# A change to a kernel

A Trainium2 kernel in raw Bass for eight cores. Each change is traced through the code before it is run; then its result is given, and at the end why.

## The inputs

From the reference program:

~~~python
D_MODEL = 1024
BATCH = 1
SEQ = 512
DEPTH = 1
MEM_LEN = 256
EPS = 1e-6
M_HEADS = 4
M_INNER = 2 * D_MODEL
M_HD = M_INNER // M_HEADS
M_CONV = 4
M_CHUNK = 128
A_HEADS = 8
A_QK = D_MODEL // 16
A_V = 2 * A_QK
A_WIDTH = A_HEADS * A_V
Q_BLOCK = 128
X_HEADS = 4
X_HD = D_MODEL // X_HEADS
X_WIDTH = X_HEADS * X_HD
REL_BUCKETS = 32
REL_MAX_DIST = 128
D_FF = 2816
N_BRANCH = 3
IN_SIZES = [M_INNER, M_INNER, M_HEADS, M_HEADS,
            A_HEADS * 2 * A_QK, A_HEADS * 2 * A_QK, A_WIDTH,
            X_WIDTH, N_BRANCH * D_MODEL]
IN_WIDTH = sum(IN_SIZES)
IN_SPLITS = [int(s) for s in np.cumsum(IN_SIZES)[:-1]]
kernel_name = 'hybrid_mlstm_diffattn_xattn_block'
~~~

The reference program's inputs, by name, type and shape, before any split over the cores:

~~~text
x: float32 [1, 512, 1024]
mem: float32 [1, 256, 1024]
positions: int32 [512]
rel_bias: float32 [32, 8]
ffn1_norm: float32 [1, 1024]
ffn1_w_gu: float32 [1, 1024, 5632]
ffn1_w_down: float32 [1, 2816, 1024]
mix_norm: float32 [1, 1024]
mem_norm: float32 [1, 1024]
w_in: float32 [1, 1024, 11272]
b_if: float32 [1, 8]
b_gate: float32 [1, 3072]
m_conv_w: float32 [1, 4, 2048]
m_conv_b: float32 [1, 2048]
m_wq: float32 [1, 4, 512, 512]
m_wk: float32 [1, 4, 512, 512]
m_wv: float32 [1, 4, 512, 512]
m_head_norm: float32 [1, 2048]
a_lam_q1: float32 [1, 64]
a_lam_k1: float32 [1, 64]
a_lam_q2: float32 [1, 64]
a_lam_k2: float32 [1, 64]
a_head_norm: float32 [1, 1024]
w_mem_kv: float32 [1, 1024, 2048]
w_branch_m: float32 [1, 2048, 1024]
w_branch_a: float32 [1, 1024, 1024]
w_branch_x: float32 [1, 1024, 1024]
w_out: float32 [1, 1024, 1024]
ffn2_norm: float32 [1, 1024]
ffn2_w_gu: float32 [1, 1024, 5632]
ffn2_w_down: float32 [1, 2816, 1024]
final_norm: float32 [1024]
~~~

## The kernel

This version passes the check below. Parts that the changes do not touch are left out, as marked.

~~~python
from contextlib import ExitStack
import numpy as np
import concourse.bass as bass
from concourse import mybir
F32 = mybir.dt.float32
F32R = mybir.dt.float32r
BF16 = mybir.dt.bfloat16
I32 = mybir.dt.int32
ALU = mybir.AluOpType
ACT = mybir.ActivationFunctionType
AX = mybir.AxisListType
CORES = 8
P = 128
S = 512
Q = S // CORES
OWN = slice(S - Q, S)
D = 1024
KD = D // P
NT = S // P
F = 2816
KF = F // P
COLS = 256
EPS = 1e-6
KB = 1024
MEM = 256
MT = MEM // P
M_HEADS = 4
M_INNER = 2 * D
M_HD = M_INNER // M_HEADS
MK = M_HD // P
XM = M_HEADS * MK
A_HEADS = 8
A_QK = 64
X_HEADS = 4
X_HD = D // X_HEADS
BUCKETS = 32
LAM_INIT = 0.2
M_SCALE = M_HD ** -0.5
A_SCALE = A_QK ** -0.5
X_SCALE = X_HD ** -0.5
HIDE = -1e30
KEYS4 = S // 4
QSTEP = 16
BSTEPS = Q // QSTEP
HALF = D // 2
C_XM, C_O, C_IF = 0, M_INNER, 2 * M_INNER
C_QA = C_IF + 2 * M_HEADS
C_KA, C_VA, C_QX, C_G = C_QA + D, C_QA + 2 * D, C_QA + 3 * D, C_QA + 4 * D
F_ROW = 32
GU = F // COLS
PARTS = ((0, 4), (4, 8), (8, GU))
LAST = len(PARTS) - 1
AHEAD = 2
HI_SLOTS = 3
def fill_blocks(h):
    if h + 1 < M_HEADS:
        return ("xm", 2 * (h + 1)), ("xm", 2 * (h + 1) + 1)
    return (("va", 0), ("va", 1)) if h + 1 == M_HEADS else (("va", 2), ("va", 3))
def next_fill(h):
    return fill_blocks(h + 1)[0] if h + 1 < M_HEADS else ("va", 2)
def fill_shape(name):
    return name, ("w_xm" if name[0] == "xm" else "w_va"), name[1], KD, COLS, True
def side_blocks(h):
    if h < 3:
        return [(("g", h, c), "w_g", 4 * h + c, 2, D, False) for c in range(4)]
    return [(("qa", c), "w_qa", c, 2, D, False) for c in range(4)]
def weight_blocks():
    order = []
    def split(name, tensor, index, kts=KD, cols=COLS):
        order.append((name, tensor, index, kts, cols, True))
    def plain(name, tensor, index, kts, cols):
        order.append((name, tensor, index, kts, cols, False))
    split(("gate1", 0), "gu1", 0)
# ... lines 74 to 98 left out
        order.extend(side_blocks(h))
        order.append(fill_shape(f1))
    plain(("wv", M_HEADS - 1), "wv", M_HEADS - 1, MK, M_HD)
    for name in fill_blocks(M_HEADS):
        order.append(fill_shape(name))
    for c in range(4):
        split(("ka", c), "w_ka", c)
        for b in range(2):
            plain(("bm", 2 * c + b), "w_bm", 2 * c + b, 2, D)
    for name in ("bx", "ba", "out"):
        for c in range(4):
            plain((name, c), f"w_{name}", c, 2, D)
    for i in range(GU + 2):
        if i < GU:
            for kh in range(2):
                plain(("gu2", i, kh), "gu2", 2 * i + kh, 4, 2 * COLS)
# ... lines 115 to 117 left out
BLOCKS = weight_blocks()
NUMBER = {b[0]: n for n, b in enumerate(BLOCKS)}
SPLIT = [n for n, b in enumerate(BLOCKS) if b[5]]
SPLIT_NO = {n: i for i, n in enumerate(SPLIT)}
HALVED = [b[0] for b in BLOCKS if b[0][0] in ("down1", "xm", "va", "ka")]
HALF_NO = {name: i for i, name in enumerate(HALVED)}
SLOTS = ([(144 + 8 * i, None) for i in range(4)] + [(136, ("up1", 3))]
         + [(120, ("xm", 2)), (128, ("xm", 2))]
         + [(16 + 8 * i, ("ka", 3)) for i in range(4)] + [(176 + 8 * i, ("ka", 3)) for i in range(3)]
         + [(48, ("bx", 3)), (56, ("bx", 3))])
def ring():
    held = [-1 if gate is None else NUMBER[gate] for _, gate in SLOTS]
    loads = [0] * len(SLOTS)
    out = []
    for n in range(len(BLOCKS)):
        slot = min((s for s in range(len(SLOTS)) if held[s] < n), key=lambda s: held[s])
        loads[slot] += 1
        out.append((slot, loads[slot], held[slot]))
        held[slot] = n
    return out
RING = ring()
TURNS = ["qx"]
# ... lines 140 to 142 left out
TURN = {n: i for i, n in enumerate(TURNS)}
ROWS = [n for n in TURNS if n[0] != "y"]
ROW = {n: i for i, n in enumerate(ROWS)}
PAR = {}
# ... lines 147 to 151 left out
PAR_COLS = _col
C_IDENT, C_FOLD, C_MASK = 0, P, 2 * P
CONST_COLS = 2 * P + Q
def build(nc, t):
    with ExitStack() as ctx:
        build_in(nc, t, ctx)
def build_in(nc, t, ctx):
    def sem(name):
        return ctx.enter_context(nc.semaphore(name))
    base = -(-nc.sbuf_base // 64) * 64
    def at(name, kb, shape, dtype=F32):
        return nc.alloc_sbuf_tensor_at(name, shape, dtype, offset=base + int(kb * KB))
    xT = at("xT", 0, [P, KD, S])
    h_hl = at("h_hl", 16, [P, 2, KD, S], F32R)
# ... lines 166 to 205 left out
    g_sig = at("g_sig", 0, [P, 3, HALF])
    ym = at("ym", 6, [P, XM, Q])
    q_x = at("q_x", 10, [P, KD, Q])
    yx = at("yx", 12, [P, KD, Q])
# ... lines 210 to 229 left out
    pv_f = at("pv_f", 103, [P, MK, Q])
    qa_bd = at("qa_bd", 104, [P, A_HEADS, P])
    o_f = at("o_f", 108, [P, COLS])
    y_t = at("y_t", 109, [P, COLS])
    junk = at("junk", 110, [P, COLS], BF16)
    va = at("va", 48, [P, NT, D])
    bias_sb = [at(f"bias_sb{i}", 64.0625 + 2 * i, [P, S]) for i in range(4)]
    probs = [at(f"probs{i}", 72.125 + 2 * i, [P, S]) for i in range(2)]
    a_T = [at(f"a_T{i}", 76.125 + i, [P, NT, Q]) for i in range(2)]
    a_mix = [at(f"a_mix{i}", 78.125 + 0.25 * i, [P, Q]) for i in range(2)]
    ka = [at(f"ka{i}", 80.125 + 2 * i, [P, S]) for i in range(4)]
    o_sq = at("o_sq", 88.125, [P, A_HEADS, Q])
    ya = at("ya", 90.125, [P, A_HEADS, Q])
    merged = at("merged", 96, [P, HALF])
    m_t = at("m_t", 98, [P, HALF])
    mg = at("mg", 100, [P, KD, Q])
    n_f = at("n_f", 102, [P, KD, Q])
    act2_T = at("act2_T", 104, [P, KF, Q])
    gs2 = [at(f"gs2_{i}", 109.5 + 0.5 * i, [P, P]) for i in range(2)]
    act2 = [at(f"act2_{i}", 110.5 + 0.5 * i, [P, P]) for i in range(2)]
    fin_gain = at("fin_gain", 92.125, [P, HALF])
    y_out = at("y_out", 88.125, [P, HALF])
    w_raw = [at(f"w_raw{i}", kb, [P, 2048]) for i, (kb, _) in enumerate(SLOTS)]
    w_lo = [at(f"w_lo{i}", kb, [P, 2048], F32R) for i, (kb, _) in enumerate(SLOTS)]
    w_hi = [at(f"w_hi{i}", 176 + 8 * i, [P, 2048], F32R) for i in range(HI_SLOTS)]
    ident = cst[:, C_IDENT:C_IDENT + P]
    fold = cst[:, C_FOLD:C_FOLD + P]
    stack = cst[:, C_FOLD:C_FOLD + Q]
    mask = cst[:, C_MASK:C_MASK + Q]
    bias_dram = nc.dram_tensor("bias_dram", [A_HEADS * 4, Q, KEYS4], F32, kind="Internal").ap()
    pair = [ctx.enter_context(nc.psum_tensor(f"pair{i}", [P, 2, S], F32)) for i in range(4)]
    def bank(b):
        return pair[b // 2][:, b % 2, :]
    def turned(b, tiles=MK):
        return bank(b)[:, 0:tiles * Q].rearrange("p (k q) -> p k q", q=Q)
    def pcol(name, k=0, n=1):
        return par[:, PAR[name][0] + k:PAR[name][0] + k + n]
    def half_rows(half):
        return slice(half * Q, (half + 1) * Q)
    def quarter(n):
        return slice(n * COLS, (n + 1) * COLS)
    raw_loaded = [sem(f"raw_loaded{i}") for i in range(len(SLOTS))]
    hi_made, lo_made, block_done, half_done = sem("hi_made"), sem("lo_made"), sem("block_done"), sem("half_done")
# ... lines 273 to 297 left out
    zeros_made, va_made, ka_made = sem("zeros_made"), sem("va_made"), sem("ka_made")
# ... lines 299 to 302 left out
    x_turned, x_T_made, x_out, yx_made = sem("x_turned"), sem("x_T_made"), sem("x_out"), sem("yx_made")
# ... lines 304 to 311 left out
    def done(engine, name):
        engine.wait_ge(block_done, NUMBER[name] + 1)
    def tile_done(engine, name, j):
        if j == 0:
            engine.wait_ge(half_done, HALF_NO[name] + 1)
        else:
            done(engine, name)
    @block.sync
    def _(sp):
        for g in range(4):
            sp.dma_start(xT[:, 2 * g:2 * g + 2, :], t["xT"][:, 2 * g:2 * g + 2, :]).then_inc(x_loaded[g], 16)
        for n, (name, tensor, index, kts, cols, _) in enumerate(BLOCKS):
            slot, _, old = RING[n]
            if old >= 0:
                sp.wait_ge(block_done, old + 1)
            sp.dma_start(w_raw[slot][:, 0:kts * cols].rearrange("p (k c) -> p k c", c=cols), t[tensor][index])\
                .then_inc(raw_loaded[slot], 16)
        out_rows = t["out"].rearrange("q (j h c) -> h q j c", h=2, c=P)
        sp.wait_ge(out_made, 1)
# ... lines 331 to 335 left out
    def _(pool):
        pool.dma_start(pos_i[:, :], t["pos"]).then_inc(pos_loaded, 16)
        pool.dma_start(rb[:, :], t["rb"]).then_inc(pos_loaded, 16)
        pool.memset(ones[:, :], 1.0).then_inc(consts_made, 1)
        pool.memset(eps_c[:, :], EPS).then_inc(consts_made, 1)
        pool.memset(lamc[0:A_QK, :], 1.0).then_inc(consts_made, 1)
        pool.wait_ge(h_ready, KD)
        pool.dma_start(mem_f[:, :, :], t["memT"]).then_inc(mem_loaded, 16)
        for i in range(BSTEPS):
            pool.wait_ge(bias_made, i + 1)
            for j in range(4):
                pool.dma_start(bias_dram[:, i * QSTEP + 4 * j:i * QSTEP + 4 * j + 4, :],
                               bias_out[j * 32:(j + 1) * 32, :].rearrange("p (q c) -> p q c", q=4))\
                    .then_inc(bias_stored, 16)
        pool.wait_ge(bias_stored, 64 * BSTEPS)
        pool.wait_ge(xo_made, 1)
        pool.wait_ge(h_ready, 2 * KD)
        pool.wait_ge(h_own_made, 1)
        for half in range(2):
            pool.dma_start(g_sig[half_rows(half), :, :].rearrange("q b c -> q (b c)"),
                           t["b_gate"][half:half + 1, :].to_broadcast([Q, 3 * HALF])).then_inc(bg_loaded, 16)
        pool.memset(qa_bd[:, :, :], 0.0).then_inc(zeros_made, 1)
        pool.wait_ge(pv_ready, M_HEADS)
        for e in range(A_HEADS):
            if e >= 4:
                pool.wait_ge(a_shifted, e - 3)
            for half in range(2):
                pool.dma_start(bias_sb[e % 4][half_rows(half), :].rearrange("q (k c) -> q k c", k=4),
                               bias_dram[4 * e:4 * e + 4, :, :].rearrange("k q c -> q k c"))\
                    .then_inc(bias_loaded[e % 4], 16)
        pool.wait_ge(x_turned, 1)
        for half in range(2):
            pool.dma_start(fin_gain[half_rows(half), :], t["fin_gain"][half:half + 1, :].to_broadcast([Q, HALF]))\
                .then_inc(fin_loaded, 16)
        pool.wait_ge(fin_loaded, 32)
        pool.wait_ge(bg_loaded, 32)
    @block.scalar
    def _(act):
        a = nc.scalar
        chain = [0]
        def link(ins):
            chain[0] += 1
            ins.then_inc(chain_a, 1)
            act.wait_ge(chain_a, chain[0])
        def hi(n):
            kts, cols = BLOCKS[n][3:5]
            slot, loads, _ = RING[n]
            i = SPLIT_NO[n]
            act.wait_ge(raw_loaded[slot], 16 * loads)
            if i >= HI_SLOTS:
                act.wait_ge(block_done, SPLIT[i - HI_SLOTS] + 1)
            a.activation(w_hi[i % HI_SLOTS][:, 0:kts * cols], w_raw[slot][:, 0:kts * cols], ACT.Copy)\
                .then_inc(hi_made, 1)
        def ahead(name):
            hi(SPLIT[SPLIT_NO[NUMBER[name]] + AHEAD])
        def hi_of(name):
            hi(NUMBER[name])
        def ln_table():
            link(a.activation(smalls[:, 49:50], eps_c[:, 0:1], ACT.Ln))
        def rsqrt_mean(ready, count, out, ln, src, n, made):
            ln_table()
            act.wait_ge(ready, count)
            link(a.activation(ln, src, ACT.Ln, bias=eps_c[:, 0:1], scale=1.0 / n))
            a.activation(out, ln, ACT.Exp, scale=-0.5).then_inc(made, 1)
# ... lines 400 to 403 left out
        for g in range(4):
            act.wait_ge(x_loaded[g], 16)
            a.activation(sq[:, 2 * g:2 * g + 2, :], xT[:, 2 * g:2 * g + 2, :], ACT.Square).then_inc(sq_made, 1)
        hi(0)
        rsqrt_mean(sum_ready, 1, rinv[:, :], lnv[:, :], bank(4), D, r_made)
        for k in range(KD):
            act.wait_ge(h_f_made, k + 1)
            a.activation(h_hl[:, 0, k, :], act_f[:, k % 2, :], ACT.Copy).then_inc(h_hi_made, 1)
        hi(1)
        def bias_step(i):
            act.wait_ge(bias_summed, i + 1)
            if i:
                act.wait_ge(bias_stored, 64 * i)
            a.activation(bias_out[:, :], bank(7), ACT.Identity, bias=rb_base).then_inc(bias_made, 1)
        def mem_kv(c):
            done(act, ("mem", c))
            src = bank(c % 2).rearrange("p (j n) -> p j n", j=2)
            if c < 4:
                dst = k_x[:, 2 * c:2 * c + 2, :]
            else:
                dst = v_x[:, :, (c - 4) * COLS:(c - 3) * COLS]
            a.activation(dst, src, ACT.Copy).then_inc(mem_kv_made, 1)
        def gate_act(i):
            done(act, ("gate1", i))
            if i:
                act.wait_ge(act_made, i)
            a.activation(gate_s[:, :, :], pair[0][:, :, :], ACT.Silu).then_inc(gate_made, 1)
        ahead(("gate1", 0))
        gate_act(0)
        for p, (lo, hi_) in enumerate(PARTS):
            for i in range(lo, hi_):
# ... lines 435 to 442 left out
                if i == 1:
                    act.wait_ge(mem_loaded, 16)
                    a.activation(mem_sq[:, :, :], mem_f[:, :, :], ACT.Square).then_inc(mem_sq_made, 1)
                if i == 2:
                    rsqrt_mean(mem_summed, 1, rinv[:, 0:MEM], lnv[:, 0:MEM], bank(5)[:, 0:MEM], D, mem_r_made)
# ... lines 448 to 479 left out
        def rows(name, src):
            i = ROW[name]
            if i >= 2:
                act.wait_ge(tok_turned, TURN[ROWS[i - 2]] + 1)
            a.activation(tok[i % 2][:, 0:src.shape[1]], src, ACT.Copy).then_inc(tok_made, 1)
        def tap3(x):
            h, e = divmod(x, MK)
            act.wait_ge(xm_made, x + 1)
            a.activation(xc[h % 2][:, e, :], xm_f[h % 2][:, e, 3:3 + S], ACT.Identity, bias=pcol("m_conv_b", x),
                         scale=pcol("m_conv_w", 16 * 3 + x)).then_inc(tap_made, 1)
        def silu(x):
            h, e = divmod(x, MK)
            act.wait_ge(conv_made, x + 1)
            a.activation(xc[h % 2][:, e, :], xc[h % 2][:, e, :], ACT.Silu).then_inc(silu_made, 1)
        def va_copy(c, j):
            tile_done(act, ("va", c), j)
            a.activation(va[:, 2 * j:2 * j + 2, c * COLS:(c + 1) * COLS],
                         bank(j).rearrange("p (s n) -> p s n", s=2), ACT.Copy).then_inc(va_made, 1)
        def token_major(h, st):
            act.wait_ge(xt_turned, NT * h + st + 1)
            a.activation(xm_tok[:, st, :], bank(2), ACT.Copy).then_inc(xt_made, 1)
# ... lines 501 to 533 left out
        def head_sq(h):
            done(act, ("wv", h))
            act.wait_ge(den_made, h + 1)
            a.activation(junk[:, :], bank(3)[:, 0:COLS], ACT.Square, scale=smalls[:, 36:37],
                         accum_out=smalls[:, 40:41]).then_inc(y_sq_made, 1)
        def head_rms(h):
            act.wait_ge(y_folded, h + 1)
            link(a.activation(smalls[:, 41:42], bank(7)[:, 386:387], ACT.Ln, bias=eps_c[:, 0:1], scale=1.0 / M_HD))
            a.activation(smalls[:, 42:43], smalls[:, 41:42], ACT.Exp, scale=-0.5).then_inc(rms_made, 1)
        for h in range(M_HEADS):
# ... lines 544 to 546 left out
            def after_tile(f, j):
                if more:
                    tap3(x0 + 2 * f + j)
                else:
                    va_copy(f, j)
# ... lines 552 to 573 left out
            if h < 3:
                act.wait_ge(g_added, h + 1)
                a.activation(g_sig[:, h, :], g_sig[:, h, :], ACT.Sigmoid).then_inc(g_sig_made, 1)
            else:
                done(act, ("qa", 3))
# ... lines 579 to 585 left out
            if more:
                silu(x0 + 3)
        def ka_copy(e):
            tile_done(act, ("ka", e // 2), e % 2)
            if e >= 4:
                act.wait_ge(a_scored, e - 3)
            a.activation(ka[e % 4][:, :], bank(e % 2), ACT.Copy).then_inc(ka_made, 1)
        def exps(e):
            act.wait_ge(a_shifted, e + 1)
            a.activation(probs[e % 2][:, :], probs[e % 2][:, :], ACT.Exp, bias=smalls[:, 8 + e % 2:9 + e % 2],
                         scale=A_SCALE, accum_out=smalls[:, 10 + e % 2:11 + e % 2]).then_inc(a_exp, 1)
        def a_copy(e):
            act.wait_ge(a_turned, e + 1)
            a.activation(a_T[e % 2][:, :, :], turned(6 + e % 2), ACT.Copy).then_inc(a_T_made, 1)
        def a_square(n):
            act.wait_ge(a_out, 4 * n + 4)
            a.activation(o_sq[:, 4 * n:4 * n + 4, :].rearrange("p h q -> p (h q)"), bank(2 - n)[:, 0:COLS], ACT.Square)\
                .then_inc(a_sq_made, 1)
        def a_rms(n):
            flat = o_sq[:, 4 * n:4 * n + 4, :].rearrange("p h q -> p (h q)")
            act.wait_ge(a_summed, n + 1)
            link(a.activation(flat, bank(4 + 2 * n)[:, 0:COLS], ACT.Ln, bias=eps_c[:, 0:1], scale=1.0 / P))
            a.activation(flat, flat, ACT.Exp, scale=-0.5).then_inc(a_r_made, 1)
# ... lines 609 to 613 left out
        hi_of(("ka", 0))
        va_copy(3, 0)
        va_copy(3, 1)
        hi_of(("ka", 1))
        ka_copy(0)
        ka_copy(1)
        exps(0)
        exps(1)
        hi_of(("ka", 2))
        ka_copy(2)
        ka_copy(3)
        a_copy(0)
        a_copy(1)
        hi_of(("ka", 3))
        exps(2)
        exps(3)
        ka_copy(4)
        a_copy(2)
        a_copy(3)
        ka_copy(5)
# ... lines 634 to 647 left out
        def mg_copy(n):
            act.wait_ge(mg_turned, n + 1)
            a.activation(mg[:, 4 * n:4 * n + 4, :], turned(6 + n), ACT.Copy).then_inc(mg_made, 1)
        def rms(first, out, made):
            for n in range(2):
                act.wait_ge(x2_made, first + n + 1)
                a.activation(m_t[:, quarter(n)], xo[:, quarter(n)], ACT.Square,
                             accum_out=smalls[:, 43 + n:44 + n]).then_inc(x2_sq_made, 1)
            ln_table()
            act.wait_ge(x2_folded, first // 2 + 1)
            link(a.activation(smalls[:, 45:46], bank(7)[:, 386:387], ACT.Ln, bias=eps_c[:, 0:1], scale=1.0 / D))
            a.activation(out, smalls[:, 45:46], ACT.Exp, scale=-0.5).then_inc(made, 1)
# ... lines 660 to 663 left out
        def act2_copy(i):
            act.wait_ge(act2_turned, i + 1)
            a.activation(act2_T[:, 2 * i:2 * i + 2, :], turned(2 + i % 2, 2), ACT.Copy).then_inc(act2_ready, 1)
        for i in range(GU + 1):
            if i < GU:
# ... lines 669 to 677 left out
    def _(dve):
        v = nc.vector
        chain = [0]
        def link(ins):
            chain[0] += 1
            ins.then_inc(chain_d, 1)
            dve.wait_ge(chain_d, chain[0])
        def lo(n):
            kts, cols = BLOCKS[n][3:5]
            slot, i = RING[n][0], SPLIT_NO[n]
            dve.wait_ge(hi_made, i + 1)
            w = slice(0, kts * cols)
            v.tensor_tensor(w_lo[slot][:, w], w_raw[slot][:, w], w_hi[i % HI_SLOTS][:, w].bitcast(F32), ALU.subtract)\
                .then_inc(lo_made, 1)
        def ahead(name):
            lo(SPLIT[SPLIT_NO[NUMBER[name]] + AHEAD])
        def lo_of(name):
            lo(NUMBER[name])
        def cols_bc(cols, tiles):
            return cols.unsqueeze(2).to_broadcast([P, tiles, Q])
        def positions():
# ... lines 699 to 732 left out
        def bias_step(i):
            if i >= 2:
                dve.wait_ge(bias_summed, i - 1)
            v.tensor_tensor(past[i % 2][:, :, :],
                            pq_s[:, i * QSTEP:(i + 1) * QSTEP].unsqueeze(2).to_broadcast([P, QSTEP, KEYS4]),
                            pk_s[:, :].unsqueeze(1).to_broadcast([P, QSTEP, KEYS4]), ALU.is_ge).then_inc(past_made, 1)
        def norm_all(gain, ready, k0, k1, base):
            def h_f(k):
                if k - k0 >= 2:
                    dve.wait_ge(ready, base + k - 1)
                elif k == k0 and base + k0:
                    dve.wait_ge(*((ready, base + k0) if k0 else (act_ready, GU)))
                v.scalar_tensor_tensor(out=act_f[:, k % 2, :], in0=xT[:, k, :], scalar=pcol(gain, k), in1=rinv[:, :],
                                       op0=ALU.mult, op1=ALU.mult).then_inc(h_f_made, 1)
# ... lines 747 to 809 left out
        def xm_copy(x):
            h, e = divmod(x, MK)
            tile_done(dve, ("xm", x // 2), x % 2)
            v.tensor_tensor(xm_f[h % 2][:, e, 3:3 + S], bank(x % 2), valid[:, :], ALU.mult).then_inc(xm_made, 1)
        def taps(x):
            h, e = divmod(x, MK)
            dve.wait_ge(tap_made, x + 1)
            for tap in range(3):
                ins = v.scalar_tensor_tensor(out=xc[h % 2][:, e, :], in0=xm_f[h % 2][:, e, tap:tap + S],
                                             scalar=pcol("m_conv_w", 16 * tap + x), in1=xc[h % 2][:, e, :],
                                             op0=ALU.mult, op1=ALU.add)
                if tap < 2:
                    link(ins)
            ins.then_inc(conv_made, 1)
        def turned_copy(name, dst, b=7, tiles=MK):
            dve.wait_ge(tok_turned, TURN[name] + 1)
            v.tensor_copy(dst, turned(b, tiles)).then_inc(fm_made, 1)
# ... lines 827 to 830 left out
        link(v.scalar_tensor_tensor(out=g_a[:, :], in0=g_f[:, :], scalar=0.0, in1=g_a[:, :], op0=ALU.min,
                                    op1=ALU.subtract))
# ... lines 833 to 880 left out
        def pv_copy(h):
            dve.wait_ge(pv_ready, h + 1)
            v.tensor_copy(pv_f[:, :, :], bank(6)[:, COLS:].rearrange("p (s q) -> p s q", q=Q)).then_inc(pv_made, 1)
            den, d = bank(7)[:, 384:385], smalls[:, 38:39]
            link(v.scalar_tensor_tensor(out=d, in0=den, scalar=-1.0, in1=em_c[:, h:h + 1], op0=ALU.mult, op1=ALU.max))
            link(v.tensor_tensor(d, den, d, ALU.max))
            v.reciprocal(smalls[:, 36:37], d).then_inc(den_made, 1)
        def y_tok(h):
            dve.wait_ge(o_made, h + 1)
            dve.wait_ge(rms_made, h + 1)
            rr = smalls[:, 37:38]
            link(v.tensor_tensor(rr, smalls[:, 36:37], smalls[:, 42:43], ALU.mult))
            v.scalar_tensor_tensor(out=y_t[:, :], in0=bank(3)[:, 0:COLS], scalar=rr, in1=o_f[:, :], op0=ALU.mult,
                                   op1=ALU.mult).then_inc(y_tok_made, 1)
        def y_m(h):
            dve.wait_ge(tok_turned, TURN[f"y{h}"] + 1)
            v.tensor_tensor(ym[:, MK * h:MK * (h + 1), :], turned(7), cols_bc(pcol("m_head_norm", MK * h, MK), MK),
                            ALU.mult).then_inc(fm_made, 1)
        for h in range(M_HEADS):
# ... lines 900 to 917 left out
            if h < 3:
                if h == 0:
                    dve.wait_ge(bg_loaded, 32)
                done(dve, ("g", h, 3))
                v.tensor_tensor(g_sig[:, h, :], bank(4), g_sig[:, h, :], ALU.add).then_inc(g_added, 1)
            lo_of(next_fill(h))
            if more:
# ... lines 925 to 934 left out
        def shift(e):
            dve.wait_ge(a_scored, e + 1)
            dve.wait_ge(bias_loaded[e % 4], 32 * (e // 4 + 1))
            if e >= 2:
                dve.wait_ge(a_turned, e - 1)
            top = smalls[:, 12 + e % 2:13 + e % 2]
            link(v.tensor_tensor_reduce(probs[e % 2][:, :], bank(4 + e % 2), bias_sb[e % 4][:, :], 1.0, HIDE * 10,
                                        ALU.add, ALU.max, top))
            v.tensor_scalar(smalls[:, 8 + e % 2:9 + e % 2], top, -A_SCALE, None, ALU.mult).then_inc(a_shifted, 1)
        def mix(e):
            dve.wait_ge(a_exp, e + 1)
            r = smalls[:, 14 + e % 2:15 + e % 2]
            link(v.reciprocal(r, smalls[:, 10 + e % 2:11 + e % 2]))
            link(v.tensor_tensor(r, r, lamc[:, :], ALU.mult))
            v.tensor_scalar(a_mix[e % 2][:, :], stack, r, None, ALU.mult).then_inc(a_mixed, 1)
        def a_norm(n):
            r = slice(4 * n, 4 * n + 4)
            dve.wait_ge(a_r_made, n + 1)
            link(v.tensor_tensor(ya[:, r, :], turned(2 - n), o_sq[:, r, :], ALU.mult))
            v.tensor_tensor(ya[:, r, :], ya[:, r, :], cols_bc(par[:, PAR_COLS + 4 * n:PAR_COLS + 4 * n + 4], 4),
                            ALU.mult).then_inc(ya_made, 1)
        pv_copy(M_HEADS - 1)
        lo_of(("va", 3))
        y_tok(M_HEADS - 1)
        lo_of(("ka", 0))
# ... lines 960 to 984 left out
            mix(e)
        dve.wait_ge(g_sig_made, 3)
        done(dve, ("bm", 7))
        v.tensor_tensor(merged[:, :], bank(3), g_sig[:, 0, :], ALU.mult).then_inc(bm_used, 1)
        a_norm(0)
        done(dve, ("bx", 3))
        link(v.tensor_tensor(m_t[:, :], bank(0), g_sig[:, 2, :], ALU.mult))
        dve.wait_ge(bm_used, 1)
        v.tensor_tensor(merged[:, :], merged[:, :], m_t[:, :], ALU.add).then_inc(bx_used, 1)
        a_norm(1)
        done(dve, ("ba", 3))
        dve.wait_ge(bx_used, 1)
        for n in range(2):
            c = quarter(n)
            link(v.tensor_tensor(m_t[:, c], bank(5)[:, c], g_sig[:, 1, c], ALU.mult))
            v.tensor_tensor(merged[:, c], merged[:, c], m_t[:, c], ALU.add).then_inc(merged_made, 1)
        done(dve, ("out", 3))
        for n in range(2):
# ... lines 1003 to 1027 left out
    def _(pe):
        mm = nc.tensor.matmul
        def take(name):
            n = NUMBER[name]
            kts, cols = BLOCKS[n][3:5]
            slot, i = RING[n][0], SPLIT_NO[n]
            pe.wait_ge(lo_made, i + 1)
            return (w_hi[i % HI_SLOTS][:, 0:kts * cols].rearrange("p (k c) -> p k c", c=cols),
                    w_lo[slot][:, 0:kts * cols].rearrange("p (k c) -> p k c", c=cols))
        def product(out, wh, wl, xh, xl, first, last):
            mm(out, wh, xh, start=first, stop=False)
            mm(out, wh, xl, start=False, stop=False)
            return mm(out, wl, xh, start=False, stop=last)
        def own(name, out, x, k0=0, first=True, last=True):
            n = NUMBER[name]
            kts, cols = BLOCKS[n][3:5]
            slot, loads, _ = RING[n]
            pe.wait_ge(raw_loaded[slot], 16 * loads)
            w = w_raw[slot][:, 0:kts * cols].rearrange("p (k h c) -> p k h c", k=kts, h=2)
            for k in range(kts):
                for half in range(2):
                    ins = mm(out[half_rows(half), :], x(k0 + k), w[:, k, half, :], start=first and k == 0,
                             stop=last and k == kts - 1, tile_position=(0, half * Q))
            ins.then_inc(block_done, 1)
        def h_tile(k):
            return h_own[:, k, :]
        def turn(name):
            n = TURN[name]
            if name[0] == "y":
                pe.wait_ge(y_tok_made, int(name[1]) + 1)
                src = y_t
            else:
                pe.wait_ge(tok_made, ROW[name] + 1)
                src = tok[ROW[name] % 2]
            if n:
                pe.wait_ge(fm_made, n)
            for j in range(4 if name in ("qx", "qa") else 2):
                ins = nc.tensor.transpose(bank(7)[:, j * P:(j + 1) * P], src[:, j * P:(j + 1) * P], ident)
            ins.then_inc(tok_turned, 1)
        def all_tokens(name, outs, x_hl, ready=None):
            wh, wl = take(name)
            kts = BLOCKS[NUMBER[name]][3]
            for k in range(kts):
                if ready:
                    pe.wait_ge(ready[0], ready[1] + k + 1)
                for j, out in enumerate(outs):
                    c = slice(j * P, (j + 1) * P)
                    ins = product(out, wh[:, k, c], wl[:, k, c], x_hl[:, 0, k, :], x_hl[:, 1, k, :], k == 0,
                                  k == kts - 1)
            ins.then_inc(block_done, 1)
        def tile_of(name, j, out, x_hl):
            wh, wl = take(name)
            kts = BLOCKS[NUMBER[name]][3]
            c = slice(j * P, (j + 1) * P)
            for k in range(kts):
                ins = product(out, wh[:, k, c], wl[:, k, c], x_hl[:, 0, k, :], x_hl[:, 1, k, :], k == 0, k == kts - 1)
            ins.then_inc(block_done if j else half_done, 1)
        def mem_block(c):
            if c < 2:
# ... lines 1087 to 1111 left out
        def bias_step(i):
            pe.wait_ge(past_made, i + 1)
            if i:
                pe.wait_ge(bias_made, i)
            for j in range(4):
                for part in range(3):
                    ins = mm(bank(7)[j * 32:(j + 1) * 32, :], step_b[part][:, :],
                             past[i % 2][:, 4 * j:4 * j + 4, :].rearrange("p q c -> p (q c)"), start=part == 0,
                             stop=part == 2, tile_position=(0, 32 * j))
            ins.then_inc(bias_summed, 1)
        def gate_block(i):
            if i:
                pe.wait_ge(gate_made, i)
            all_tokens(("gate1", i), [pair[0][:, j, :] for j in range(2)], h_hl, (h_ready, 0) if i == 0 else None)
        def mix_sum(m):
            if m == 0:
                pe.wait_ge(act_made, GU)
            pe.wait_ge(mix_sq_made, m + 1)
            mm(bank(2), ones[:, :], sqb[m % 2][:, :], start=m == 0, stop=m == KD - 1).then_inc(mix_summed, 1)
# ... lines 1131 to 1170 left out
        def xm_tile(x):
            if x < 2:
                pe.wait_ge(mem_kv_made, 8)
            else:
                pe.wait_ge(xm_made, x - 1)
            tile_of(("xm", x // 2), x % 2, bank(x % 2), h_hl)
        def va_tile(c, j):
            if c:
                pe.wait_ge(va_made, 2 * (c - 1) + j + 1)
            else:
                pe.wait_ge(xm_made, XM - 1 + j)
            wh, wl = take(("va", c))
            for st in (2 * j, 2 * j + 1):
                out = bank(j)[:, st % 2 * COLS:(st % 2 + 1) * COLS]
                r = slice(st * P, (st + 1) * P)
                for k in range(KD):
                    ins = product(out, h_hl[:, 0, k, r], h_hl[:, 1, k, r], wh[:, k, :], wl[:, k, :], k == 0, k == KD - 1)
            ins.then_inc(block_done if j else half_done, 1)
# ... lines 1189 to 1237 left out
        def token_major(h, st):
            n = NT * h + st
            if n:
                pe.wait_ge(xt_made, n)
            for e in range(MK):
                ins = nc.tensor.transpose(bank(2)[:, e * P:(e + 1) * P],
                                          xm_f[h % 2][:, e, 3 + st * P:3 + (st + 1) * P], ident)
            ins.then_inc(xt_turned, 1)
        def head_num(h):
            if h == 0:
                pe.wait_ge(yx_made, 1)
            pe.wait_ge(pv_made, h + 1)
            own(("wv", h), bank(3)[:, 0:COLS], lambda k: pv_f[:, k, :])
        def head_fold(h):
            pe.wait_ge(y_sq_made, h + 1)
            mm(bank(7)[:, 386:387], fold, smalls[:, 40:41], start=True, stop=True).then_inc(y_folded, 1)
        for h in range(M_HEADS):
            def fill_tile(f, j):
                if h + 1 < M_HEADS:
                    xm_tile(MK * (h + 1) + 2 * f + j)
                else:
                    va_tile(f, j)
# ... lines 1260 to 1295 left out
            pe.wait_ge(sw_made, h + 1)
            pe.wait_ge(xt_made, NT * (h + 1))
            for e in range(MK):
                for st in range(NT):
# ... lines 1300 to 1302 left out
                for st in range(NT):
                    ins = mm(bank(7)[half_rows(half), 384:385], s_w[:, st, :], ones[:, 0:1], start=st == 0,
                             stop=st == NT - 1, tile_position=(0, half * Q))
            ins.then_inc(pv_ready, 1)
        def ka_tile(e):
            c, j = divmod(e, 2)
            if c:
                pe.wait_ge(ka_made, e - 1)
            else:
                pe.wait_ge(va_made, 7 + j)
            tile_of(("ka", c), j, bank(j), h_hl)
        def scores(e):
            pe.wait_ge(ka_made, e + 1)
            if e >= 2:
                pe.wait_ge(a_shifted, e - 1)
            mm(bank(4 + e % 2), qa_bd[:, e, :], ka[e % 4][:, :], start=True, stop=True).then_inc(a_scored, 1)
        def mixed(e):
            pe.wait_ge(a_mixed, e + 1)
            if e >= 2:
                pe.wait_ge(a_T_made, e - 1)
            for k in range(NT):
                ins = mm(bank(6 + e % 2)[:, k * Q:(k + 1) * Q], probs[e % 2][:, k * P:(k + 1) * P], a_mix[e % 2][:, :],
                         start=True, stop=True)
            ins.then_inc(a_turned, 1)
        def head_out(e):
            pe.wait_ge(a_T_made, e + 1)
            for k in range(NT):
                ins = mm(bank(2 - e // 4)[:, e % 4 * Q:(e % 4 + 1) * Q], va[:, k, e * P:(e + 1) * P], a_T[e % 2][:, k, :], start=k == 0,
                         stop=k == NT - 1)
            ins.then_inc(a_out, 1)
        def head_sum(n):
            pe.wait_ge(a_sq_made, n + 1)
            mm(bank(4 + 2 * n)[:, 0:COLS], ones[:, :], o_sq[:, 4 * n:4 * n + 4, :].rearrange("p h q -> p (h q)"),
               start=True, stop=True).then_inc(a_summed, 1)
        def bm_block(m):
            own(("bm", m), bank(3), lambda k: ym[:, k, :], 2 * m, m == 0, m == 7)
        def bx_block(c):
            own(("bx", c), bank(0), lambda k: yx[:, k, :], 2 * c, c == 0, c == 3)
        va_tile(2, 0)
        head_num(M_HEADS - 1)
        va_tile(2, 1)
        head_fold(M_HEADS - 1)
        va_tile(3, 0)
        turn(f"y{M_HEADS - 1}")
        va_tile(3, 1)
        turn("qa")
        ka_tile(0)
        ka_tile(1)
        bm_block(0)
        bm_block(1)
        pe.wait_ge(fm_made, TURN["qa"] + 1)
        scores(0)
        scores(1)
        ka_tile(2)
        ka_tile(3)
        mixed(0)
        mixed(1)
        scores(2)
        scores(3)
        bm_block(2)
        bm_block(3)
        head_out(0)
        head_out(1)
        ka_tile(4)
        mixed(2)
        mixed(3)
        ka_tile(5)
        scores(4)
        scores(5)
        bm_block(4)
        bm_block(5)
        head_out(2)
        head_out(3)
        ka_tile(6)
        mixed(4)
        mixed(5)
        ka_tile(7)
        scores(6)
        scores(7)
        bm_block(6)
        bm_block(7)
        pe.wait_ge(ka_made, 8)
        head_out(4)
        head_out(5)
        bx_block(0)
        bx_block(1)
        mixed(6)
        mixed(7)
        pe.wait_ge(a_shifted, A_HEADS)
        head_sum(0)
        bx_block(2)
        head_out(6)
        head_out(7)
        bx_block(3)
        head_sum(1)
        for c in range(4):
            if c % 2 == 0:
                pe.wait_ge(ya_made, c // 2 + 1)
            own(("ba", c), bank(5), lambda k: ya[:, k, :], 2 * c, c == 0, c == 3)
        def turn_rows(b, src, n):
            for j in range(2):
                c = n * COLS + j * P
                ins = nc.tensor.transpose(bank(b)[:, j * P:(j + 1) * P], src[:, c:c + P], ident)
            return ins
        for n in range(2):
            pe.wait_ge(merged_made, n + 1)
            turn_rows(6 + n, merged, n).then_inc(mg_turned, 1)
        for c in range(4):
            if c % 2 == 0:
# ... lines 1412 to 1416 left out
        def fold_x(first):
            pe.wait_ge(x2_sq_made, first + 2)
            for n in range(2):
                ins = mm(bank(7)[:, 386:387], fold, smalls[:, 43 + n:44 + n], start=n == 0, stop=n == 1)
            ins.then_inc(x2_folded, 1)
        def turn_act(i):
            pe.wait_ge(act2_made, i + 1)
            if i >= 2:
                pe.wait_ge(act2_ready, i - 1)
            nc.tensor.transpose(bank(2 + i % 2)[:, 0:P], act2[i % 2][:, :], ident).then_inc(act2_turned, 1)
# ... lines 1427 to 1441 left out
        fold_x(2)
def column_blocks(w, cols):
    rows, n = w.shape
    return np.ascontiguousarray(w.reshape(rows // P, P, n // cols, cols).transpose(2, 1, 0, 3))
def halved(w):
    rows, n = w.shape
    return w.reshape(rows, n // (2 * P), 2, P).transpose(0, 2, 1, 3).reshape(rows, n)
def own_blocks(w, kts):
    rows, n = w.shape
    return np.ascontiguousarray(w.reshape(-1, kts, P, n).transpose(0, 2, 1, 3))
def head_blocks(w):
    return np.concatenate([own_blocks(halved(x), MK) for x in w])
def feature_major(a):
    return np.ascontiguousarray(a.T.reshape(-1, P, a.shape[0]).transpose(1, 0, 2))
def bucket_starts():
    n = np.arange(1, 256)
    large = 16 + (np.log(np.maximum(n, 1) / np.float32(16)) / np.log(128 / 16) * 16).astype(np.int32)
    bucket = np.where(n < 16, n, np.minimum(large, BUCKETS - 1))
    first = [0.5] + [float(n[np.argmax(bucket >= b)]) for b in range(1, BUCKETS)]
    return np.tile(np.array(first, np.float32), 4).reshape(P, 1)
def constants():
    slot, q = np.arange(P)[:, None], np.arange(Q)[None, :]
    eye, own = np.eye(P, dtype=np.float32), np.eye(Q, dtype=np.float32)
    hidden = np.where(slot <= P - Q + q, 0.0, HIDE).astype(np.float32)
    return np.concatenate([eye, np.tile(own, (2, 2)), hidden], axis=1)
def layer_arrays(a):
# ... lines 1468 to 1499 left out
    before = np.concatenate([rb[0:1], rb[:-1]])
    first = np.tile(np.repeat(rb[0], 4), 4).reshape(P, 1)
    out["rb"] = np.concatenate([np.tile(rb, (4, 1)), np.tile(before, (4, 1)), first, bucket_starts()], axis=1)
    return {n: np.ascontiguousarray(x) for n, x in out.items()}
def core_arrays(a, core):
    def rotated(x):
        return np.roll(x, -Q * (core + 1), axis=0)
    valid = (np.arange(S) >= S - Q * (core + 1)).astype(np.float32)
    return {"xT": feature_major(rotated(a["x"])), "pos": rotated(a["positions"]).reshape(1, S),
            "valid": np.ascontiguousarray(np.tile(valid, (P, 1)))}
def kernel(**inputs):
# ... lines 1511 to 1520 left out
    t = {name: nc.dram_tensor(f"in_{name}", x.shape, _mybir.dt.from_np(x.dtype), kind="ExternalInput").ap()
         for name, x in maps[0].items()}
    t["out"] = nc.dram_tensor("out", (Q, D), F32, kind="ExternalOutput").ap()
# ... lines 1524 to 1528 left out
~~~

## The check

Each version is built for the chip and then run in the instruction-level simulator with its race detector on. The run must end, and the outputs must be finite and agree with the reference within bounds. A version can fail by a data race, a semaphore race, a deadlock, NaN or inf, wrong values, a read of memory that it has not written, or a refusal by the build. The simulator fills memory that was never written with NaN and refuses most reads of bytes that still belong to an earlier tile.

## Change 1, to the kernel above

~~~diff
--- before.py
+++ after.py
@@ -51,7 +51,7 @@
 PARTS = ((0, 4), (4, 8), (8, GU))
 LAST = len(PARTS) - 1
 AHEAD = 2
-HI_SLOTS = 3
+HI_SLOTS, HI_LATER = 3, 2
 def fill_blocks(h):
     if h + 1 < M_HEADS:
         return ("xm", 2 * (h + 1)), ("xm", 2 * (h + 1) + 1)
@@ -102,10 +102,13 @@
     for name in fill_blocks(M_HEADS):
         order.append(fill_shape(name))
     for c in range(4):
+        plain(("bm", 2 * c), "w_bm", 2 * c, 2, D)
         split(("ka", c), "w_ka", c)
-        for b in range(2):
-            plain(("bm", 2 * c + b), "w_bm", 2 * c + b, 2, D)
-    for name in ("bx", "ba", "out"):
+        plain(("bm", 2 * c + 1), "w_bm", 2 * c + 1, 2, D)
+        if c:
+            plain(("bx", c - 1), "w_bx", c - 1, 2, D)
+    plain(("bx", 3), "w_bx", 3, 2, D)
+    for name in ("ba", "out"):
         for c in range(4):
             plain((name, c), f"w_{name}", c, 2, D)
     for i in range(GU + 2):
@@ -121,10 +124,20 @@
 SPLIT_NO = {n: i for i, n in enumerate(SPLIT)}
 HALVED = [b[0] for b in BLOCKS if b[0][0] in ("down1", "xm", "va", "ka")]
 HALF_NO = {name: i for i, name in enumerate(HALVED)}
-SLOTS = ([(144 + 8 * i, None) for i in range(4)] + [(136, ("up1", 3))]
-         + [(120, ("xm", 2)), (128, ("xm", 2))]
-         + [(16 + 8 * i, ("ka", 3)) for i in range(4)] + [(176 + 8 * i, ("ka", 3)) for i in range(3)]
-         + [(48, ("bx", 3)), (56, ("bx", 3))])
+def hi_slots():
+    held = [-1] * HI_SLOTS
+    out = []
+    for i, n in enumerate(SPLIT):
+        later = i - SPLIT_NO[NUMBER[("if", 0)]] - 1
+        slot = i % HI_SLOTS if later < 0 else later % HI_LATER
+        out.append((slot, held[slot]))
+        held[slot] = n
+    return out
+HI = hi_slots()
+SLOTS = ([(144 + 8 * i, None) for i in range(4)] + [(136, ("up1", 3)), (192, ("if", 0))]
+         + [(120, ("xm", 2)), (128, ("xm", 2)), (88, ("ka", 0)), (96, ("ka", 0))]
+         + [(16 + 8 * i, ("ka", 3)) for i in range(4)] + [(176 + 8 * i, ("ka", 3)) for i in range(2)]
+         + [(80, ("bx", 2)), (64, ("bx", 3)), (48, ("ba", 0)), (56, ("ba", 0)), (72, ("ba", 0))])
 def ring():
     held = [-1 if gate is None else NUMBER[gate] for _, gate in SLOTS]
     loads = [0] * len(SLOTS)
@@ -238,17 +251,17 @@
     a_T = [at(f"a_T{i}", 76.125 + i, [P, NT, Q]) for i in range(2)]
     a_mix = [at(f"a_mix{i}", 78.125 + 0.25 * i, [P, Q]) for i in range(2)]
     ka = [at(f"ka{i}", 80.125 + 2 * i, [P, S]) for i in range(4)]
-    o_sq = at("o_sq", 88.125, [P, A_HEADS, Q])
-    ya = at("ya", 90.125, [P, A_HEADS, Q])
-    merged = at("merged", 96, [P, HALF])
-    m_t = at("m_t", 98, [P, HALF])
-    mg = at("mg", 100, [P, KD, Q])
-    n_f = at("n_f", 102, [P, KD, Q])
+    o_sq = at("o_sq", 108, [P, A_HEADS, Q])
+    ya = at("ya", 110, [P, A_HEADS, Q])
+    merged = at("merged", 6, [P, HALF])
+    m_t = at("m_t", 8, [P, HALF])
+    mg = at("mg", 10, [P, KD, Q])
+    n_f = at("n_f", 12, [P, KD, Q])
     act2_T = at("act2_T", 104, [P, KF, Q])
     gs2 = [at(f"gs2_{i}", 109.5 + 0.5 * i, [P, P]) for i in range(2)]
     act2 = [at(f"act2_{i}", 110.5 + 0.5 * i, [P, P]) for i in range(2)]
-    fin_gain = at("fin_gain", 92.125, [P, HALF])
-    y_out = at("y_out", 88.125, [P, HALF])
+    fin_gain = at("fin_gain", 14, [P, HALF])
+    y_out = at("y_out", 0, [P, HALF])
     w_raw = [at(f"w_raw{i}", kb, [P, 2048]) for i, (kb, _) in enumerate(SLOTS)]
     w_lo = [at(f"w_lo{i}", kb, [P, 2048], F32R) for i, (kb, _) in enumerate(SLOTS)]
     w_hi = [at(f"w_hi{i}", 176 + 8 * i, [P, 2048], F32R) for i in range(HI_SLOTS)]
@@ -363,7 +376,7 @@
                 pool.dma_start(bias_sb[e % 4][half_rows(half), :].rearrange("q (k c) -> q k c", k=4),
                                bias_dram[4 * e:4 * e + 4, :, :].rearrange("k q c -> q k c"))\
                     .then_inc(bias_loaded[e % 4], 16)
-        pool.wait_ge(x_turned, 1)
+        pool.wait_ge(x_out, 1)
         for half in range(2):
             pool.dma_start(fin_gain[half_rows(half), :], t["fin_gain"][half:half + 1, :].to_broadcast([Q, HALF]))\
                 .then_inc(fin_loaded, 16)
@@ -382,9 +395,10 @@
             slot, loads, _ = RING[n]
             i = SPLIT_NO[n]
             act.wait_ge(raw_loaded[slot], 16 * loads)
-            if i >= HI_SLOTS:
-                act.wait_ge(block_done, SPLIT[i - HI_SLOTS] + 1)
-            a.activation(w_hi[i % HI_SLOTS][:, 0:kts * cols], w_raw[slot][:, 0:kts * cols], ACT.Copy)\
+            hi_slot, before = HI[i]
+            if before >= 0:
+                act.wait_ge(block_done, before + 1)
+            a.activation(w_hi[hi_slot][:, 0:kts * cols], w_raw[slot][:, 0:kts * cols], ACT.Copy)\
                 .then_inc(hi_made, 1)
         def ahead(name):
             hi(SPLIT[SPLIT_NO[NUMBER[name]] + AHEAD])
@@ -589,7 +603,7 @@
             tile_done(act, ("ka", e // 2), e % 2)
             if e >= 4:
                 act.wait_ge(a_scored, e - 3)
-            a.activation(ka[e % 4][:, :], bank(e % 2), ACT.Copy).then_inc(ka_made, 1)
+            a.activation(ka[e % 4][:, :], bank(0), ACT.Copy).then_inc(ka_made, 1)
         def exps(e):
             act.wait_ge(a_shifted, e + 1)
             a.activation(probs[e % 2][:, :], probs[e % 2][:, :], ACT.Exp, bias=smalls[:, 8 + e % 2:9 + e % 2],
@@ -599,7 +613,7 @@
             a.activation(a_T[e % 2][:, :, :], turned(6 + e % 2), ACT.Copy).then_inc(a_T_made, 1)
         def a_square(n):
             act.wait_ge(a_out, 4 * n + 4)
-            a.activation(o_sq[:, 4 * n:4 * n + 4, :].rearrange("p h q -> p (h q)"), bank(2 - n)[:, 0:COLS], ACT.Square)\
+            a.activation(o_sq[:, 4 * n:4 * n + 4, :].rearrange("p h q -> p (h q)"), bank(2 - 2 * n)[:, 0:COLS], ACT.Square)\
                 .then_inc(a_sq_made, 1)
         def a_rms(n):
             flat = o_sq[:, 4 * n:4 * n + 4, :].rearrange("p h q -> p (h q)")
@@ -617,13 +631,13 @@
         hi_of(("ka", 1))
         ka_copy(0)
         ka_copy(1)
+        hi_of(("ka", 2))
         exps(0)
         exps(1)
-        hi_of(("ka", 2))
         ka_copy(2)
-        ka_copy(3)
         a_copy(0)
         a_copy(1)
+        ka_copy(3)
         hi_of(("ka", 3))
         exps(2)
         exps(3)
@@ -687,7 +701,7 @@
             slot, i = RING[n][0], SPLIT_NO[n]
             dve.wait_ge(hi_made, i + 1)
             w = slice(0, kts * cols)
-            v.tensor_tensor(w_lo[slot][:, w], w_raw[slot][:, w], w_hi[i % HI_SLOTS][:, w].bitcast(F32), ALU.subtract)\
+            v.tensor_tensor(w_lo[slot][:, w], w_raw[slot][:, w], w_hi[HI[i][0]][:, w].bitcast(F32), ALU.subtract)\
                 .then_inc(lo_made, 1)
         def ahead(name):
             lo(SPLIT[SPLIT_NO[NUMBER[name]] + AHEAD])
@@ -950,7 +964,7 @@
         def a_norm(n):
             r = slice(4 * n, 4 * n + 4)
             dve.wait_ge(a_r_made, n + 1)
-            link(v.tensor_tensor(ya[:, r, :], turned(2 - n), o_sq[:, r, :], ALU.mult))
+            link(v.tensor_tensor(ya[:, r, :], turned(2 - 2 * n), o_sq[:, r, :], ALU.mult))
             v.tensor_tensor(ya[:, r, :], ya[:, r, :], cols_bc(par[:, PAR_COLS + 4 * n:PAR_COLS + 4 * n + 4], 4),
                             ALU.mult).then_inc(ya_made, 1)
         pv_copy(M_HEADS - 1)
@@ -988,7 +1002,7 @@
         v.tensor_tensor(merged[:, :], bank(3), g_sig[:, 0, :], ALU.mult).then_inc(bm_used, 1)
         a_norm(0)
         done(dve, ("bx", 3))
-        link(v.tensor_tensor(m_t[:, :], bank(0), g_sig[:, 2, :], ALU.mult))
+        link(v.tensor_tensor(m_t[:, :], bank(1), g_sig[:, 2, :], ALU.mult))
         dve.wait_ge(bm_used, 1)
         v.tensor_tensor(merged[:, :], merged[:, :], m_t[:, :], ALU.add).then_inc(bx_used, 1)
         a_norm(1)
@@ -1032,7 +1046,7 @@
             kts, cols = BLOCKS[n][3:5]
             slot, i = RING[n][0], SPLIT_NO[n]
             pe.wait_ge(lo_made, i + 1)
-            return (w_hi[i % HI_SLOTS][:, 0:kts * cols].rearrange("p (k c) -> p k c", c=cols),
+            return (w_hi[HI[i][0]][:, 0:kts * cols].rearrange("p (k c) -> p k c", c=cols),
                     w_lo[slot][:, 0:kts * cols].rearrange("p (k c) -> p k c", c=cols))
         def product(out, wh, wl, xh, xl, first, last):
             mm(out, wh, xh, start=first, stop=False)
@@ -1306,11 +1320,11 @@
             ins.then_inc(pv_ready, 1)
         def ka_tile(e):
             c, j = divmod(e, 2)
-            if c:
-                pe.wait_ge(ka_made, e - 1)
+            if e:
+                pe.wait_ge(ka_made, e)
             else:
-                pe.wait_ge(va_made, 7 + j)
-            tile_of(("ka", c), j, bank(j), h_hl)
+                pe.wait_ge(va_made, 7)
+            tile_of(("ka", c), j, bank(0), h_hl)
         def scores(e):
             pe.wait_ge(ka_made, e + 1)
             if e >= 2:
@@ -1327,7 +1341,7 @@
         def head_out(e):
             pe.wait_ge(a_T_made, e + 1)
             for k in range(NT):
-                ins = mm(bank(2 - e // 4)[:, e % 4 * Q:(e % 4 + 1) * Q], va[:, k, e * P:(e + 1) * P], a_T[e % 2][:, k, :], start=k == 0,
+                ins = mm(bank(2 - e // 4 * 2)[:, e % 4 * Q:(e % 4 + 1) * Q], va[:, k, e * P:(e + 1) * P], a_T[e % 2][:, k, :], start=k == 0,
                          stop=k == NT - 1)
             ins.then_inc(a_out, 1)
         def head_sum(n):
@@ -1337,7 +1351,7 @@
         def bm_block(m):
             own(("bm", m), bank(3), lambda k: ym[:, k, :], 2 * m, m == 0, m == 7)
         def bx_block(c):
-            own(("bx", c), bank(0), lambda k: yx[:, k, :], 2 * c, c == 0, c == 3)
+            own(("bx", c), bank(1), lambda k: yx[:, k, :], 2 * c, c == 0, c == 3)
         va_tile(2, 0)
         head_num(M_HEADS - 1)
         va_tile(2, 1)
@@ -1347,53 +1361,54 @@
         va_tile(3, 1)
         turn("qa")
         ka_tile(0)
+        bm_block(0)
         ka_tile(1)
-        bm_block(0)
         bm_block(1)
         pe.wait_ge(fm_made, TURN["qa"] + 1)
         scores(0)
         scores(1)
         ka_tile(2)
-        ka_tile(3)
         mixed(0)
         mixed(1)
+        bm_block(2)
+        ka_tile(3)
+        bm_block(3)
         scores(2)
         scores(3)
-        bm_block(2)
-        bm_block(3)
+        pe.wait_ge(va_made, 8)
+        bx_block(0)
         head_out(0)
         head_out(1)
         ka_tile(4)
         mixed(2)
         mixed(3)
+        bm_block(4)
         ka_tile(5)
+        bm_block(5)
         scores(4)
         scores(5)
-        bm_block(4)
-        bm_block(5)
+        bx_block(1)
         head_out(2)
         head_out(3)
         ka_tile(6)
         mixed(4)
         mixed(5)
+        bm_block(6)
         ka_tile(7)
+        bm_block(7)
         scores(6)
         scores(7)
-        bm_block(6)
-        bm_block(7)
+        bx_block(2)
         pe.wait_ge(ka_made, 8)
         head_out(4)
         head_out(5)
-        bx_block(0)
-        bx_block(1)
+        bx_block(3)
         mixed(6)
         mixed(7)
         pe.wait_ge(a_shifted, A_HEADS)
         head_sum(0)
-        bx_block(2)
         head_out(6)
         head_out(7)
-        bx_block(3)
         head_sum(1)
         for c in range(4):
             if c % 2 == 0:
~~~

### Trace

1. Hunks in diff order.
- `HI_SLOTS, HI_LATER = 3, 2`: two hi slots later on.
- `weight_blocks`: the ka, bm and bx blocks are interleaved.
- `hi_slots()`, `SLOTS`: new raw slots at 192, 88, 96, 80, 64 and 72 KB; 192 KB is removed from the (ka,3) group; 48 and 56 KB now gate on (ba,0).
- Buffers `o_sq`, `ya`, `merged`, `m_t`, `mg`, `n_f`, `fin_gain`, `y_out` move.
- Pool: the `fin_gain` wait becomes `x_out`.
- ACT, DVE and PE index w_hi through `HI`.
- ka tiles and copies use bank 0 only; heads 4-7 output goes to bank 0; bx goes to bank 1.
- ACT order: `hi_of(("ka", 2))` moves earlier and `ka_copy(3)` later.
- PE order is rearranged, with a new wait `va_made, 8`.

2. Does PE finish blocks in list order, as the counter `block_done` needs? The list is now bm0, ka0, bm1 | bm2, ka1, bm3, bx0 | bm4, ka2, bm5, bx1 | bm6, ka3, bm7, bx2 | bx3, ba0. PE runs ka_tile(0), bm0, ka_tile(1) (increments for ka0), bm1, ka_tile(2), bm2, ka_tile(3) (ka1), bm3, bx0, then bm4, ka2, bm5, bx1, then bm6, ka3, bm7, bx2, bx3. The orders agree. `half_done` keeps its order, since `HALVED` gains nothing.

3. Do two hi slots suffice around ka? The splits va2, va3, ka0, ka1, ka2, ka3 alternate, so hi(ka0) waits for va2, hi(ka1) for va3, hi(ka2) for ka0 and hi(ka3) for ka1. On ACT, `va_copy(3, 1)` precedes hi(ka1) and already waits for va3. `ka_copy(1)` precedes hi(ka2) and waits for ka0. `ka_copy(3)` precedes hi(ka3) and waits for ka1. No new cycle arises here. Earlier call sites are partly left out and are not judged.

4. Bank 0 handoff: `pe.wait_ge(ka_made, e)` for e=1 needs `ka_copy(0)`, which waits for `half_done` from tile 0. For e=3 it needs `ka_copy(2)`, which ACT runs before `a_copy(0)`. PE's mixed(0) and mixed(1) come before tile 3, so the a_copies that stand before `ka_copy(3)` can run. For e=7 it needs `ka_copy(6)`. head_out(4) follows `pe.wait_ge(ka_made, 8)`. Tile 0 waits for `va_made` 7, the bank 0 copy of va 3. The order holds.

5. Bank 1: bx0 follows `pe.wait_ge(va_made, 8)`, which is `va_copy(3, 1)`, the last reader of bank 1. DVE reads bank(1) after `done(dve, ("bx", 3))`. The head outputs 4-7 in bank 0 are read by `a_square(1)` and `a_norm(1)` through `2 - 2 * n` = 0. The three index forms agree: for e=7, `2 - 7 // 4 * 2` = 0.

6. The moved small buffers. `merged` at 6-8 KB and `m_t` at 8-10 KB lie over `ym` (6-10 KB). Merged's first write follows `done(dve, ("bm", 7))`, after the last ym read. `mg` is at 10-12 KB over q_x. `n_f` is at 12-14 KB over yx, which bx3 has finished with. `o_sq` at 108-110 KB lies over o_f and y_t. Its first write waits for `a_out` 4, and turn y3, which reads y_t, is much earlier on PE. `ya` starts at 110 KB over junk, and its write follows the squares. The use of `x_out` and the first write of `fin_gain` rest partly on left-out lines.

7. Slot 5 at 192 KB is gated on ("if", 0). Splits up to `if` use `i % 3`, and later ones use slots 0 and 1 (176, 184 KB). The gate covers the last user of `w_hi[2]`. It closes on `slot = i % HI_SLOTS if later < 0 else later % HI_LATER`.

8. Slots 8 and 9 at 88 and 96 KB are gated on (ka, 0). `pv_f` (103-104 KB) lies inside slot 9, and its last read is the wv3 block, before ka0. Does slot 8 touch anything alive afterwards? `ka = [at(f"ka{i}", 80.125 + 2 * i, [P, S])`: each takes 512 × 4 = 2048 bytes, so ka[3] covers 86.125 to 88.125 KB. Slot 8 covers 88 to 96 KB. The overlap is 0.125 KB, 128 bytes, which is the last 32 floats of ka[3] and the first 32 of `w_raw[8]`. The old `o_sq` stood at 88.125 KB, which agrees with that end.

9. Which block takes slot 8, and when? Let N be the number of ka0. By N the eight slots 0-7 are in rotation and hold N-7 to N, the latest of their gates being (xm,2), well over eight blocks back. Blocks N+1 to N+7 (bm1, bm2, ka1, bm3, bx0, bm4, ka2) take the slots holding N-7 to N-1. At N+8 (bm5) three slots tie at held = N, and `min` takes ka0's own slot because its index is below 8. N+9 (bx1) takes slot 8. SP issues that load after `sp.wait_ge(block_done, old + 1)` with old = N; no load before it waits for more than N+1. The load of 2 × 1024 floats fills the whole slot.

10. What orders it with ka[3]? `ka_copy(3)` waits for `tile_done` of ka1, and the `a_scored` wait applies only for e >= 4. The copy writes 88-88.125 KB on ACT. Before it ACT waits for `raw_loaded` of the ka2 slot (N+7), a different DMA from bx1's, and PE has not yet taken bx1. So the DMA of bx1 and ACT's write of ka[3] have no wait between them. The Trainium skill's DMA page ("DMA: Bandwidth & Descriptors") says that only a DMA's full completion increment shows its data landed, and no such wait stands before `ka_copy(3)`. scores(3) on PE reads the same bytes, equally unordered with the load. If the DMA lands first, the copy also spoils bx1's first 32 columns. That is a race on every schedule.

11. Remaining slots. Slot 17 at 64-72 KB is gated on (bx, 3). The `bias_sb` buffers cover 64.0625-72.0625 KB, with bias_sb2 from 68.0625 KB and bias_sb3 from 70.0625 KB. PE issues bx3 before `pe.wait_ge(a_shifted, A_HEADS)`, and nothing up to bx3 waits for shift(7). Block bx3 done therefore does not show that DVE has read the bias of head 7, so a load there is a second unordered pair, met later. Slot 16 at 80-88 KB, gated on (bx, 2), follows scores(7) on PE, so the ka reads are past. Slots 48, 56 and 72 KB wait for ba0, after head_out(7), so va, probs and a_T are finished.

12. Ranking: the first fault is bx1's load into slot 8 against the ACT write and PE read of ka[3], in 128 shared bytes. The bias slot follows. No deadlock was found in the printed order. The wrong values that could result come after the race report. The expected result is a data race in SBUF.

Verdict before the run: it fails with a data race (chance of passing: 4 in 100).

### Result

The version failed with a data race.

~~~text
RaceCondition: Single-core race (core 0)
WRITE(ka3_139) without proper synchronization with prior op WRITE(w_raw8_161) that updates raw_loaded8 to 16, but this WRITE only waited on raw_loaded8 >= 0. The prior op is SDMA packets on HWDGE queue of SP (qSPDynamicHW) engines 0,1,2,3,4,5,6,7,8,9,10,11,12,13,14,15 (#109 on engine 0).
Prior Instruction I-412 :  SP DMACopy wait:S[block_done]>=97 out=[dt.float32@w_raw8_161_set:[[2048, 128], [1, 2048]]] in=[dt.float32@in_w_bx_set+262144:[[2048, 128], [1, 2048]]] queue=qSPDynamicHW mode=Copy oob_is_err=True cce_op=AluOpType.bypass single_packet=False ant_dge_precooked=True  update:S[raw_loaded8]+=16
Current Instruction I-1153 : ACT Activation wait:S[block_done]>=100 out=[dt.float32@ka3_139_set:[[512, 128], [1, 512]]] in=[dt.float32@pair0_set:[[1024, 128], [1, 512]], 0, 1, 0] func=ActivationFunctionType.Copy  update:S[ka_made]++1
~~~

## Trying a fix

Steps 8 to 10 found this fault. WRITE(w_raw8_161), I-412, is the load of bx1 into slot 8 behind block_done>=97; WRITE(ka3_139), I-1153, is ka_copy(3) behind block_done>=100 and raw_loaded8>=0. They share 128 bytes at 88 KB. Step 11's bias slot needs its own cure.

~~~diff
--- before.py
+++ after.py
@@ -138,5 +138,5 @@
          + [(120, ("xm", 2)), (128, ("xm", 2)), (88, ("ka", 0)), (96, ("ka", 0))]
          + [(16 + 8 * i, ("ka", 3)) for i in range(4)] + [(176 + 8 * i, ("ka", 3)) for i in range(2)]
-         + [(80, ("bx", 2)), (64, ("bx", 3)), (48, ("ba", 0)), (56, ("ba", 0)), (72, ("ba", 0))])
+         + [(80, ("bx", 2)), (64, ("ba", 0)), (48, ("ba", 0)), (56, ("ba", 0)), (72, ("ba", 0))])
 def ring():
     held = [-1 if gate is None else NUMBER[gate] for _, gate in SLOTS]
@@ -251,5 +251,5 @@
     a_T = [at(f"a_T{i}", 76.125 + i, [P, NT, Q]) for i in range(2)]
     a_mix = [at(f"a_mix{i}", 78.125 + 0.25 * i, [P, Q]) for i in range(2)]
-    ka = [at(f"ka{i}", 80.125 + 2 * i, [P, S]) for i in range(4)]
+    ka = [at(f"ka{i}", 80 + 2 * i, [P, S]) for i in range(4)]
     o_sq = at("o_sq", 108, [P, A_HEADS, Q])
     ya = at("ya", 110, [P, A_HEADS, Q])
~~~

The four ka buffers then fill 80 to 88 KB exactly: a_mix ends at 78.625 KB, slot 8 starts at 88 KB, and slot 16 waits for bx2, after scores(7). Slot 17 waits for ba0, which PE issues after a_shifted 8, so shift(7) has read its bias. The later gate only reassigns later blocks. The main risk is a left-out buffer still alive at 80 KB or under another new slot; that looks unlikely. Chance of passing: 80 in 100.

The patched version passed the check.

The run confirms that the two edits together pass, though not on a chip. By the printed offsets, `ka` at 80 KB removes the shared bytes, so it cures the reported race and adds no wait. The `("ba", 0)` gate on slot 17 answers step 11's pair, but no run tested it alone. It gives up only the freedom to load that slot once bx3 is done: the load must now wait for ba0. No printed line shows another place to mend. That nothing left out lives at 80 KB was a guess, which the pass supports.

## Why change 1 failed

The deciding rule comes from the message and the code: an engine access to bytes that a DMA writes needs a wait or an explicit drain that orders the two, or separate bytes. Before the change no raw slot stood at 88 KB.

A chip could be harmed, though this was not run there. The Trainium skill's page "DMA: Bandwidth & Descriptors" says only the full increment shows landed data. If the copy lands last, it destroys 32 values per partition of the bx1 weights; if the load lands between the copy and the read by `scores(3)`, it destroys 32 key columns.

The trace in hindsight. Steps 8, 9 and 10 decided the case and hold: the overlap, the block that takes slot 8, and the missing wait. The message confirms them.

Step 11's second fault, slot 17 gated on `("bx", 3)` before `shift(7)` is known finished, agrees with the printed lines, though parts of the ACT and DVE order are left out. No run reported it. The patched version lacks it: the gate is `("ba", 0)`, and PE reaches ba0 only after `pe.wait_ge(a_shifted, A_HEADS)`.

Steps 3 and 6 left earlier hi calls and `fin_gain` open on left-out lines. The first result settled neither; the patched version keeps both as changed and passes, so the check found no fault in them.

To carry over. When a weight ring gains a slot in memory that other buffers use, compute each buffer's exact start and end in bytes, above all where offsets are fractions of a KB. Then check that waits order the slot's first load after the last write and read of every buffer it still overlaps, by every engine and DMA, or move the buffer off its bytes.
